# A change to a kernel

A Trainium2 kernel in raw Bass. Each change is traced through the code before it is run; then its result is given, and at the end why.

## The inputs

From the reference program:

~~~python
D_MODEL = 2048
BATCH = 1
SEQ = 256
DEPTH = 2
N_MIXERS = 3
EPS = 1e-6
Q_BLOCK = 128
MLSTM_HEADS = 8
MLSTM_DV = D_MODEL // MLSTM_HEADS
MLSTM_DQK = MLSTM_DV // 2
MLSTM_CHUNK = 128
MLSTM_CONV = 3
MLSTM_QK_CH = 2 * MLSTM_HEADS * MLSTM_DQK
MLSTM_COLS = MLSTM_QK_CH + 2 * MLSTM_HEADS * MLSTM_DV + 4 * MLSTM_HEADS
MLA_HEADS = D_MODEL // 128
MLA_NOPE = 128
MLA_ROPE = 64
MLA_DV = 128
MLA_KV_RANK = 512
ROPE_BASE = 10000.0
MLA_COLS = MLA_HEADS * (MLA_NOPE + MLA_ROPE) + MLA_KV_RANK + MLA_ROPE
DIL_GROUPS = ((128, 1), (512, 4), (2048, 16))
DIL_HEADS = D_MODEL // 256
DIL_DH = 128
DIL_COLS = len(DIL_GROUPS) * 3 * DIL_HEADS * DIL_DH
N_EXPERTS = 16
N_GROUPS = 4
EXPERTS_PER_GROUP = N_EXPERTS // N_GROUPS
TOP_K = 2
D_EXPERT = D_MODEL // 4
kernel_name = "hybrid_mlstm_mla_dilated_moe_encoder"
~~~

The reference program's inputs, by name, type and shape:

~~~text
x: float32 [1, 256, 2048]
norm_mix: float32 [2, 2048]
norm_ffn: float32 [2, 2048]
a_w_in: float32 [1, 2048, 6176]
a_conv_w: float32 [1, 3, 2048]
a_gate_b: float32 [1, 32]
a_out_norm: float32 [1, 2048]
a_w_out: float32 [1, 2048, 2048]
b_w_in: float32 [1, 2048, 3648]
b_kv_norm: float32 [1, 512]
b_w_ukv: float32 [1, 512, 4096]
b_q_norm: float32 [1, 192]
b_k_norm: float32 [1, 192]
b_w_out: float32 [1, 2048, 2048]
c_w_in: float32 [0, 2048, 9216]
c_q_norm: float32 [0, 3, 128]
c_k_norm: float32 [0, 3, 128]
c_w_out: float32 [0, 1024, 2048]
router_w: float32 [2048, 16]
router_b: float32 [16]
moe_w_gate: float32 [2, 16, 2048, 512]
moe_w_up: float32 [2, 16, 2048, 512]
moe_w_down: float32 [2, 16, 512, 2048]
~~~

## The kernel

This version passes the check below. Parts that the changes do not touch are left out, as marked.

~~~python
import concourse.bass as bass
from concourse import mybir
from contextlib import ExitStack
P = 128
D = 2048
SEQ = 256
NT = SEQ // P
DC = D // P
EPS = 1e-6
UNIT_K = 4
UNIT_C = 512
RING = 8
# ... lines 13 to 27 left out
N_EXP = 16
# ... lines 29 to 32 left out
PAIRS = N_EXP // 2
SLOTS = 64
EXTRA = SEQ // SLOTS - 1
OVER_PAIRS = EXTRA * (N_EXP // 2)
PAIR_UNITS = 24
LAYER_PAIRS = PAIRS + OVER_PAIRS
LAYER_GATHERS = LAYER_PAIRS + 1
MIDDLE = PAIRS - 2
C_ID = 0
C_TRI = 128
C_ONE = 256
C_IOTA = 384
C_MASK = 640
C_LT = 896
C_COS = 912
C_SIN = C_COS + 2 * ROPE
C_ALL = C_SIN + 2 * ROPE
MASKED = 1e30
TINY = 1.1754944e-38
V_MIX = 0
V_FFN = 32
V_CONV = 64
V_KV = 112
V_ROWS = 116
V_OUT = 116
V_ALL = 132
U_QK = 0
U_V = U_QK + 16
U_O = U_V + 16
# ... lines 62 to 67 stand in the diff
U_BOUT = U_PAIRS + 5 * (HEADS_B // 2)
# ... lines 69 to 89 stand in the diff
        slots.append(s)
        turns.append(held[s])
    return slots, turns
PLACE, TURN = places()
S_CKV = U_MOE0
S_PAIRS = S_CKV + 4
S_BOUT = S_PAIRS + 5 * (HEADS_B // 2)
S_ALL = S_BOUT + 16
ROW = 40
NORMS = ("n0", "n2")
TURNS = ("h", "n2")
N2_BANKS = (0, 4, 6, 2)
OVER_PE = (("gathered", 4 * OVER_PAIRS + 4), ("a_turned", OVER_PAIRS), ("sel_turned", OVER_PAIRS), ("y_done", 3 * OVER_PAIRS),
           ("scattered", 8 * OVER_PAIRS))
OVER_ACT = (("sig", OVER_PAIRS), ("at_ready", OVER_PAIRS), ("y_ready", 4 * OVER_PAIRS))
OVER_DVE = (("sel_ready", OVER_PAIRS + 1), ("xg_ready", 4 * OVER_PAIRS + 4), ("a_ready", 2 * OVER_PAIRS),
            ("sct_ready", OVER_PAIRS), ("x_added", 8 * OVER_PAIRS), ("y_low", 4 * OVER_PAIRS))
def pair_turn(l, i):
    return LAYER_PAIRS * l + i + (OVER_PAIRS if i >= MIDDLE else 0)
def gather_turn(l, i):
    return LAYER_GATHERS * l + i + (OVER_PAIRS + 1 if i >= MIDDLE else 0)
OUT_BANKS = (((6, 7), (0, 1), (2, 3), (0, 1)), ((6, 7), (4, 5), (1, 3), (0, 2)))
HEAD_ORDER = ((0, 0), (0, 1), (0, 2), (1, 0), (1, 1), (1, 2), (0, 3), (1, 3),
              (2, 0), (2, 1), (2, 2), (2, 3), (3, 0), (3, 1), (3, 2), (3, 3))
OUT_ORDER = ((0, 0), (0, 1), (0, 2), (1, 0), (1, 1), (1, 2), (2, 0), (2, 1),
             (0, 3), (1, 3), (2, 2), (2, 3), (3, 0), (3, 1), (3, 2), (3, 3))
N_PAIR = HEADS_B // 2
class Chain:
    def __init__(self, eng, sem, base=0):
        self.eng, self.sem, self.base, self.n = eng, sem, base, 0
    def __call__(self, ins):
        self.n += 1
        ins.then_inc(self.sem, 1)
        self.eng.wait_ge(self.sem, self.base + self.n)
def trunk(nc, w, out):
# ... lines 125 to 131 left out
    with ctx:
# ... lines 133 to 135 left out
        def sem(name):
            if name not in sems:
                sems[name] = ctx.enter_context(nc.semaphore(name))
            return sems[name]
# ... lines 140 to 142 left out
        def at(name, offset, shape, dt=f32):
            return nc.alloc_sbuf_tensor_at(name, shape, dt, offset=offset)
        def sb(name, shape, dt=f32):
# ... lines 146 to 150 left out
            return at(name, offset, shape, dt)
        X = sb("X", [P, NT, D])
# ... lines 153 to 156 left out
        HI = [sb(f"HI{s}", [P, UNIT_K, UNIT_C], f32r) for s in range(2)]
        OV = [at(f"OV{s}", over_at + s * UNIT_K * UNIT_C * 4, [P, UNIT_K, UNIT_C]) for s in range(4)]
        OVER_DOUBLE = [at(f"OVD{s}", over_at + 2 * s * UNIT_K * UNIT_C * 4, [P, 2, UNIT_K, UNIT_C]) for s in range(2)]
        WIDE_DOUBLE = at("WIDED", over_at - 2 * UNIT_K * UNIT_C * 4, [P, 2, UNIT_K, UNIT_C])
        DOUBLE = {}
        ring, LO = [], []
        for s in range(RING):
            here = top[0]
            if s % 2 == 0:
                DOUBLE[s] = at(f"DOUBLE{s}", here, [P, 2, UNIT_K, UNIT_C])
            ring.append(sb(f"ring{s}", [P, UNIT_K, UNIT_C]))
            LO.append(at(f"LO{s}", here, [P, UNIT_K, UNIT_C], f32r))
        DOUBLE[RING + 2], DOUBLE[RING + 4], DOUBLE[RING + 6] = OVER_DOUBLE[1], WIDE_DOUBLE, OVER_DOUBLE[0]
        CON = sb("CON", [P, C_ALL])
# ... lines 171 to 183 left out
        SSB = sb("SSB", [P, NT, D // UNIT_C])
        TRI_R, ONE_R = (sb(f"{n}_R", [P, P], f32r) for n in ("TRI", "ONE"))
        PS = ctx.enter_context(nc.psum_tensor("PS", [P, 8, 512], f32))
        IDENT = CON[:, C_ID:C_ID + P]
        TRI = CON[:, C_TRI:C_TRI + P]
        ONES = CON[:, C_ONE:C_ONE + P]
        AREA_W = 13760
        area_at = top[0]
        AREA = sb("AREA", [P, AREA_W])
        WGP = [at(f"WG_{n}", area_at + 4 * a, [P, DC, P], f32r) for n, a in (("hi", 4096), ("lo", 6144))]
        WKRP = [at(f"WKR_{n}", area_at + 4 * a, [P, DC, ROPE], f32r) for n, a in (("hi", 10680), ("lo", 11704))]
        CKH = at("CKH", area_at + 4 * 11704, [P, RC, SEQ], f32r)
        CKL = at("CKL", area_at + 4 * 12728, [P, RC, SEQ], f32r)
        def carve(whole, limit, sizes):
            at_, views = 0, {}
            for name, shape in sizes:
# ... lines 200 to 202 left out
                v = whole[:, at_:at_ + n]
# ... lines 204 to 212 left out
        a_ = carve(AREA, AREA_W, [
            ("QKT", (DC, SEQ)), ("VA", (NT, HEADS_A, VW)), ("R", (SEQ,)), ("COLT", (8, ROW)), ("MP", (8,)),
            ("RSEL", (2, 2 * SEQ)), ("KW", (2, P)), ("CS", (2, VW)), ("Z", (2, SEQ)),
            ("NS", (4, VW)), ("DEN", (8,)), ("DT", (2, SEQ)), ("OGS", (NT, UNIT_C))])
        a_["WG"] = a_["RSEL"][:, 0, :].rearrange("p (c n) -> p c n", c=DC)
        a_["T"] = a_["OGS"]
        HTH = at("HTH", area_at, [P, DC, SEQ], f32r)
        HTL = at("HTL", area_at + 4 * DC * SEQ, [P, NT, HEADS_A // 2, 2 * VW], f32r)
        RS = [at(f"RS_{n}", area_at + 4 * (8808 + SEQ * 2 * n), [P, 2 * SEQ], f32r) for n in range(2)]
        XT0 = at("XT0", over_at, [P, DC, SEQ])
        a_.update(carve(XNF, 2 * D, [
            ("PAD", (2, SEQ + 2)), ("CT", (2, SEQ)), ("SGC", (2, SEQ)), ("LI", (SEQ,)),
            ("LF", (SEQ,)), ("T1", (SEQ,)), ("T2", (SEQ,)), ("B", (SEQ,)), ("RQ", (4, SEQ))]))
        b_ = carve(AREA, 11704, [
            ("OT", (DC, SEQ)), ("KVP", (2 * NT, UNIT_C)), ("QP", (NT, PAIR_Q)), ("QG", (DQ_B,)), ("KG", (DQ_B,)),
            ("KR", (NT, ROPE)), ("KRT", (NT, ROPE)), ("KRR", (NT, ROPE)), ("SS", (8,)), ("RT", (8,)), ("RN", (8,)),
            ("HB", (3072,))])
        b_.update(carve(AREA, DC * SEQ, [("CKV", (NT, RANK)), ("FREE", (DC, ROPE)), ("T", (2, 512)), ("JUNK", (RANK,))]))
        b_["WKR"] = AREA[:, 9656:10680].rearrange("p (c n) -> p c n", c=DC)
        b_["T4"] = AREA[:, 4608:6656].rearrange("p (a b) -> p a b", a=4)
        KRX = AREA[0:ROPE, 7424:7680]
        XNT = XNF.rearrange("p (n a b) -> p n a b", n=8, a=4)
        DIAG = a_["R"].rearrange("p (t c) -> p t c", t=NT)
        SQUARE = a_["QKT"].rearrange("p a b -> p (a b)")[:, 0:D]
        def gate_types(v, y):
            return v.rearrange("p c (y d h) -> p c y d h", y=2, d=2)[:, :, y, :, 0:HEADS_A]
        HB = [XNF[:, 0:3072], b_["HB"]]
        SQ = XNF[:, 3072:4096]
        m_ = carve(AREA, 9104, [
            ("XT", (DC, SEQ)), ("SEL", (2, P)), ("SELG", (2, P)), ("XG", (DC, P)), ("SIG", (F,)), ("A", (F,)),
            ("AT", (FC, P)), ("GP", (NT, 2)), ("GS", (1,)),
            ("SC", (NT, N_EXP)), ("SR", (NT, N_EXP)), ("GATE", (NT, N_EXP)),
# ... lines 245 to 250 stand in the diff
        XTF = (XT0, m_["XT"])
        def head_slots(v, g, cols):
            return v[:, :, :].rearrange("p (y s) n -> p s y n", y=2)[:, 2 * g:2 * g + 2, :, cols]
        def pair_slots(v):
            return v.rearrange("p (s y n) -> p s y n", s=2, y=2)
        rows_ = carve(AREA, AREA_W, [("ROWS", (P,)), ("ROWS2", (P,))])
        ROWS, ROWS2 = rows_["ROWS"], rows_["ROWS2"][0:16, :]
        def hb(p, at, shape):
            n = 1
            for s in shape:
                n *= s
            v = HB[p][:, at:at + n]
            if len(shape) == 2:
                v = v.rearrange("p (a b) -> p a b", a=shape[0])
            if len(shape) == 3:
                v = v.rearrange("p (a b c) -> p a b c", a=shape[0], b=shape[1])
            return v
        QN = [hb(0, 256 * p, (NT, NOPE)) for p in range(2)]
        KN = [hb(0, 512 + 256 * p, (NT, NOPE)) for p in range(2)]
        RQ_, RK_, ROT, ROS = (hb(0, 1024 + 256 * n, (NT, 2, ROPE)) for n in range(4))
        QKN = [hb(0, 2048 + 512 * p, (512,)) for p in range(2)]
        QKR = hb(1, 0, (512,))
        PR = [hb(1, 512 + 512 * p, (2, SEQ)) for p in range(2)]
        PT = [hb(1, 1536 + 512 * p, (2, SEQ)) for p in range(2)]
        def pair_sums(a, g):
            return SMA[:, a, :].rearrange("p (t h) -> p t h", t=NT)[:, :, 2 * g:2 * g + 2]
        def vec(at, n=1):
            return VEC[:, ds(at, n)]
        def vec4(at):
            return VEC[:, at:at + 4].unsqueeze(2).broadcast_to([P, 4, P])
        def ps4(bank):
            return PS[:, bank, :].rearrange("p (a b) -> p a b", a=4)
        def unit_arrived(eng, u):
            eng.wait_ge(sem(f"unit_loaded_{PLACE[u]}"), 16 * TURN[u])
        def flat(v):
            return v[:, :, :].rearrange("p k c -> p (k c)")
        def flat4(v):
            return v[:, :, :, :].rearrange("p h k c -> p (h k c)")
        def in_double(u):
            return DOUBLE[PLACE[u] // 2 * 2][:, PLACE[u] % 2, :, :]
        def gate_rows(layer):
            return (w[n][layer].rearrange("e (q p k) f -> e q p (k f)", p=P, k=2 * UNIT_K)
                    for n in ("moe_w_gate", "moe_w_up"))
        def down_rows(layer):
            return w["moe_w_down"][layer].rearrange("e (c p k) d -> e c p (k d)", p=P, k=2)
        def half(v, k):
            return v[:, UNIT_K * UNIT_C * k:UNIT_K * UNIT_C * (k + 1)]
        def expert_sources(wg, wu, wd, i):
            for q in range(2):
                for m in (wg, wu):
                    for e in range(2):
                        yield m[2 * i + e, q]
            for c in range(2):
                for e in range(2):
                    yield wd[2 * i + e, c]
        def stream(s):
            return s if s < S_CKV else s - S_CKV + U_CKV
        def width(s):
            return PAIR_Q if S_PAIRS <= s < S_BOUT and (s - S_PAIRS) % 5 < 4 else UNIT_C
        block = ctx.enter_context(nc.Block())
        @block.sync
        def _(sp):
# ... lines 313 to 319 stand in the diff
                sp.dma_start(flat(slot) if len(src.shape) == 2 else slot[:, :, 0:src.shape[-1]], src)\
                    .then_inc(sem(f"unit_loaded_{PLACE[u]}"), 16)
            def matrix(base, view, blocks, first_col):
                def body(i):
                    for n in range(8):
                        c = first_col + UNIT_C * (2 * i + n // 4)
                        unit(base + n, view[n % 4][:, :, ds(c, UNIT_C)], i)
                if base == 0:
                    body(0)
                    small_loads()
                    base, first_col, blocks = base + 8, first_col + 2 * UNIT_C, blocks - 2
                if blocks == 2:
                    body(0)
                else:
                    with sp.Fori(0, blocks // 2) as i:
                        body(i)
            def k_view(m):
                return m.rearrange("(q k p) c -> q p k c", p=P, k=UNIT_K)
            def experts(layer, base):
# ... lines 339 to 375 stand in the diff
                sp.dma_start(CON[:, C_TRI:C_ALL], w["consts"][:, C_TRI:C_ALL]).then_inc(sem("tables_loaded"), 16)
                sp.dma_start(RW[:, :, :], w["router_w"].rearrange("(c p) n -> p c n", p=P)).then_inc(sem("router_loaded"), 16)
                sp.dma_start(RB[:, :], w["router_b"].rearrange("(a n) -> a n", a=1).broadcast_to([P, N_EXP]))\
                    .then_inc(sem("router_loaded"), 16)
                sp.wait_ge(sem("wg_zeroed"), 3)
                for d in range(2):
                    for y in range(2):
                        sp.dma_start(GBC[32 * d:32 * d + HEADS_A, y:y + 1],
                                     w["a_gate_b"][0, (2 * d + y) * HEADS_A:(2 * d + y + 1) * HEADS_A]
                                     .rearrange("(h a) -> h a", a=1)).then_inc(sem("gate_bias"), 16)
            for t in range(NT):
                sp.dma_start(X[:, t, :], w["x"][0, t * P:(t + 1) * P, :]).then_inc(sem(f"x_loaded_{t}"), 16)
            a_in = k_view(w["a_w_in"][0])
            matrix(U_QK, a_in, 4, 0)
            matrix(U_V, a_in, 4, QK_CH)
            matrix(U_O, a_in, 4, QK_CH + D)
            a_out = k_view(w["a_w_out"][0])
            for n, (b, k) in enumerate(HEAD_ORDER):
                unit(U_AOUT + n, a_out[k][:, :, ds(UNIT_C * b, UNIT_C)])
            experts(0, U_MOE0)
# ... lines 396 to 402 stand in the diff
            for i in range(HEADS_B // 2):
                for n in range(4):
                    unit(U_PAIRS + 5 * i + n, b_in[n][:, :, i * PAIR_Q:(i + 1) * PAIR_Q])
                if i == 0:
                    sp.wait_ge(sem("x_final"), 8)
                    sp.dma_start(b_["QG"], w["b_q_norm"].broadcast_to([P, DQ_B])).then_inc(sem("qk_gains"), 16)
                    sp.dma_start(b_["KG"], w["b_k_norm"].broadcast_to([P, DQ_B])).then_inc(sem("qk_gains"), 16)
                unit(U_PAIRS + 5 * i + 4, ukv[:, :, i * UNIT_C:(i + 1) * UNIT_C])
            b_out = k_view(w["b_w_out"][0])
            for n, (b, k) in enumerate(OUT_ORDER):
                unit(U_BOUT + n, b_out[k][:, :, ds(UNIT_C * b, UNIT_C)])
            experts(1, U_MOE1)
            for d in range(4):
                sp.wait_ge(sem("x_final"), 8 + 2 * d + 2)
                cols = slice(UNIT_C * d, UNIT_C * (d + 1))
                sp.dma_start(out.rearrange("b (t p) d -> p (b t) d", p=P)[:, :, cols], X[:, :, cols]).then_inc(sem("stored"), 16)
            sp.wait_ge(sem("stored"), 16 * 4)
        @block.gpsimd
        def _(pool):
            pool.dma_start(VFF[:, :, :].rearrange("p l (q k) -> p l q k", k=2 * UNIT_K),
                           w["norm_ffn"].rearrange("l (q p k) -> p l q k", p=P, k=2 * UNIT_K)).then_inc(sem("gains_loaded"), 16)
            for part in WGP:
                pool.memset(part[:, :, :].bitcast(f32), 0.0).then_inc(sem("wg_zeroed"), 1)
            pool.memset(GBC[:, :], 0.0).then_inc(sem("wg_zeroed"), 1)
            for g in range(4):
# ... lines 428 to 435 left out
            for l in range(2):
# ... lines 437 to 449 left out
                wg, wu = gate_rows(l)
                wd = down_rows(l)
                with pool.If(flag > 0):
                    with pool.Fori(0, EXTRA) as q:
                        with pool.Fori(0, PAIRS) as i:
                            j = q * PAIRS + i
                            whole = list(expert_sources(wg, wu, wd, i))
                            srcs = [half(whole[2 * b + e], k) for b in range(PAIR_UNITS // 4) for k in range(2) for e in range(2)]
                            for n, src in enumerate(srcs):
                                pool.wait_ge(sem(f"over_free_{l}"), j * PAIR_UNITS + n + 1)
                                pool.sem_inc(sem("over_turns"), 1)
                                pool.dma_start(flat(OV[n % 4]), src).then_inc(sem(f"over_loaded_{l}_{n % 4}"), 16)
                    pool.wait_ge(sem(f"over_free_{l}"), 4 + OVER_PAIRS * PAIR_UNITS)
                pool.sem_inc(sem("over_done"), 1)
        @block.tensor
        def _(pe):
            used = sem("unit_used")
            def turn_tokens(v, g, t, bank):
                for k in range(4):
                    c = 4 * g + k
                    last = pe.transpose(PS[:, bank, k * P:(k + 1) * P], v[:, t, c * P:(c + 1) * P], IDENT)
                last.then_inc(sem("turned"), 1)
            def three(out, l, r, first, last):
                pe.matmul(out, l[0], r[0], start=first, stop=False)
                pe.matmul(out, l[0], r[1], start=False, stop=False)
                return pe.matmul(out, l[1], r[0], start=False, stop=last)
            def token_unit(s, banks, lhs, k0, first, last, by_block=False, tokens=None, weights_first=False):
                n = width(s)
                high, low = HI[s % 2], LO[PLACE[stream(s)]]
# ... lines 479 to 484 left out
                for blocks in ([0], [1]) if by_block else ([0, 1],):
                    for p, (part, weights, what) in enumerate(passes):
# ... lines 487 to 490 left out
                        for kk in range(UNIT_K):
                            for t in blocks:
                                mm = pe.matmul(PS[:, banks[t], 0:n], lhs(k0 + kk, t)[part], weights[:, kk, 0:n],
                                               start=first and kk == 0 and p == 0, stop=last and kk == UNIT_K - 1 and p == 2)
                    if by_block and blocks == [0]:
                        mm.then_inc(sem("first_block"), 1)
                mm.then_inc(used, 1)
# ... lines 498 to 504 left out
            def router_side(l, free, before):
                def turn(b):
                    for t in range(NT):
                        pe.wait_ge(sem(free), before + 2 * b + t + 1)
                        for k in range(4):
                            c = 4 * b + k
                            last = pe.transpose(PS[:, 4 + t, k * P:(k + 1) * P], X[:, t, c * P:(c + 1) * P], IDENT)
                        last.then_inc(sem("x_turned"), 1)
                def logits(b):
# ... lines 514 to 519 left out
                return turn, logits
# ... lines 521 to 526 left out
            for n in range(8):
# ... lines 528 to 532 left out
                for k in range(4):
                    c = 4 * g + k
                    last = pe.transpose(PS[:, n, k * P:(k + 1) * P], X[:, t, c * P:(c + 1) * P], IDENT)
                last.then_inc(sem("x0_turned"), 1)
            def spread_roots():
                pe.wait_ge(sem("tables_loaded"), 16)
                pe.wait_ge(sem("diag_ready"), 1)
                for t in range(NT):
                    last = pe.matmul(PS[:, 7, t * P:(t + 1) * P], ONES, DIAG[:, t, :], start=True, stop=True)
                last.then_inc(sem("roots_spread"), 1)
            for b in range(4):
                for n in range(4):
# ... lines 545 to 550 left out
                    for p, (weights, tokens) in enumerate(((HI[u % 2], XTH), (HI[u % 2], XTL), (LO[PLACE[u]], XTH))):
# ... lines 552 to 556 left out
                        for ch in range(4):
                            if b >= 2 and n == 0 and p == 0:
                                pe.wait_ge(sem("qk_free"), 4 * (b - 2) + ch + 1)
                            for kk in range(UNIT_K):
                                k = UNIT_K * n + kk
                                last = pe.matmul(PS[:, 4 * (b % 2) + ch, 0:SEQ], weights[:, kk, ch * P:(ch + 1) * P],
                                                 tokens[:, k, :], start=k == 0 and p == 0, stop=k == DC - 1 and p == 2)
                    last.then_inc(used, 1)
                    if b == 0 and n == 2:
                        spread_roots()
            def v_block(b):
# ... lines 568 to 571 left out
                for n in range(4):
                    token_unit(U_V + 4 * b + n, (2 * (b % 2), 2 * (b % 2) + 1), XTP, UNIT_K * n, n == 0, n == 3)
# ... lines 574 to 590 left out
            for h in range(HEADS_A):
                def o_unit(n):
# ... lines 593 to 596 left out
                    token_unit(u, (6, 7), XTP, UNIT_K * q, q == 0, q == 3)
# ... lines 598 to 607 left out
                else:
                    pe.wait_ge(sem("v_free"), 2 * (D // UNIT_C))
# ... lines 610 to 640 left out
            def head_unit(k):
                b, n = HEAD_ORDER[k]
                token_unit(U_AOUT + k, OUT_BANKS[0][b], HTP, UNIT_K * n, n == 0, n == 3, k == 15, chunks("h", n))
            turn, logits = router_side(0, "aout_free", 0)
            pe.wait_ge(sem("router_loaded"), 32)
            pe.wait_ge(sem("o_free"), 2 + HEADS_A)
            for k in range(3):
                head_unit(k)
            pe.wait_ge(sem("intra_ready"), 4 * HEADS_A)
            pe.wait_ge(sem("inter_read"), HEADS_A)
            for t in range(NT):
                pe.wait_ge(sem("xn_ready"), 7 + t)
                turn_tokens(XN, 3, t, 2 + t)
            for k in range(3, 8):
                head_unit(k)
            turn(0)
            pe.wait_ge(sem("xt_tmp"), 8)
            head_unit(8)
            logits(0)
            turn(1)
            head_unit(9)
            logits(1)
            head_unit(10)
            head_unit(11)
            pe.wait_ge(sem("aout_free"), 4)
            head_unit(12)
            turn(2)
            head_unit(13)
            logits(2)
            head_unit(14)
            head_unit(15)
            turn(3)
            logits(3).then_inc(sem("logits"), 1)
            def route(l):
                pe.wait_ge(sem("mask_ready"), l + 1)
                pe.matmul(PS[:, 1, 0:N_EXP], TRI_R[:, :], MK[:, 0, :], start=True, stop=True)
                pe.matmul(PS[:, 1, N_EXP:2 * N_EXP], ONE_R[:, :], MK[:, 0, :], start=True, stop=False)
                pe.matmul(PS[:, 1, N_EXP:2 * N_EXP], TRI_R[:, :], MK[:, 1, :], start=False, stop=True)\
                    .then_inc(sem("positions"), 1)
                pe.matmul(PS[:, 5, 0:N_EXP], ONE_R[:, :], MK[:, 0, :], start=True, stop=False)
                pe.matmul(PS[:, 5, 0:N_EXP], ONE_R[:, :], MK[:, 1, :], start=False, stop=True)\
                    .then_inc(sem("counts"), 1)
            def turn_final(g):
                for t in range(NT):
                    pe.wait_ge(sem("x_final"), 2 * g + t + 1)
                    turn_tokens(X, g, t, N2_BANKS[g] + t)
            def experts(l, base):
                def order(n):
                    return n // 4 * 4 + 2 * (n % 2) + n // 2 % 2
                def gather(m, j, groups=range(4), first=False):
                    pe.wait_ge(sem(m + "sel_ready"), j + 1)
                    for g in groups:
                        bank = 2 + g % 2
                        if first:
                            pe.wait_ge(sem("xn_ffn"), 8 * l + NT * (g + 1))
                        if g >= 2:
                            pe.wait_ge(sem(m + "xg_ready"), 4 * j + g - 1)
                        for k in range(4):
                            c = 4 * g + k
                            for t in range(NT):
                                last = pe.matmul(PS[:, bank, k * P:(k + 1) * P], XN[:, t, c * P:(c + 1) * P],
                                                 m_["SEL"][:, t, :], start=(t == 0), stop=(t == NT - 1))
                        last.then_inc(sem(m + "gathered"), 1)
                def scatter(m, j, d, final=False):
                    pe.wait_ge(sem(m + "y_low"), 4 * j + d + 1)
                    for t in range(NT):
                        if d > 0 and final:
                            pe.wait_ge(sem("x_final"), 8 * l + 2 * d + t - 1)
                        elif d > 0:
                            pe.wait_ge(sem(m + "x_added"), 8 * (j - l) + 2 * d + t - 1)
                        pe.matmul(PS[:, 2 + t, :], SCT[:, t * P:(t + 1) * P], YH[:, d, :], start=True, stop=False)
                        pe.matmul(PS[:, 2 + t, :], SCT[:, t * P:(t + 1) * P], YL[:, d, :], start=False, stop=True)\
# ... lines 713 to 719 stand in the diff
                    if not first:
                        pe.wait_ge(sem(m + "xg_ready"), 4 * g + 4)
                    for q in range(2):
                        if first:
                            gather(m, g, (2 * q, 2 * q + 1), True)
                        for up in range(2):
                            for k in range(2):
                                if first and up == 0:
                                    pe.wait_ge(sem(m + "xg_ready"), 4 * g + 2 * q + k + 1)
                                units = [8 * q + 4 * up + 2 * e + k for e in range(2)]
                                for n in units:
                                    arrived(n)
                                for kk in range(UNIT_K):
                                    c = 8 * q + UNIT_K * k + kk
                                    for e in range(2):
                                        last = pe.matmul(PS[64 * e:64 * e + 64, up, :], m_["XG"][:, c, 64 * e:64 * e + 64],
                                                         slot(units[e])[:, kk, :], start=(c == 0), stop=(c == DC - 1))
                                        if kk == UNIT_K - 1:
                                            finished(last, units[e])
                                if k == 0 and prev and (following or 2 * q + up < 3):
                                    scatter(m, j - 1, 2 * q + up)
                    if following:
                        if prev:
                            pe.wait_ge(sem(m + "x_added"), 8 * (j - l))
                        gather(m, following)
                    elif prev:
                        scatter(m, j - 1, 3)
                    pe.wait_ge(sem(m + "a_ready"), 2 * j + 2)
# ... lines 748 to 757 left out
                    for c in range(FC):
                        units = [16 + 4 * (c // 2) + 2 * e + c % 2 for e in range(2)]
                        for n in units:
                            arrived(n)
                        for d in range(4):
                            if c == 0 and d == 2:
                                pe.wait_ge(sem(m + "sct_ready"), j + 1)
                            for e in range(2):
                                last = pe.matmul(PS[64 * e:64 * e + 64, 4 + d, :], m_["AT"][:, c, 64 * e:64 * e + 64],
                                                 slot(units[e])[:, d, :], start=(c == 0), stop=(c == FC - 1))
                                if d == 3:
                                    finished(last, units[e])
                            if c == FC - 1 and d < 3:
                                last.then_inc(sem(m + "y_done"), 1)
                    if following:
                        pe.wait_ge(sem(m + "xg_ready"), 4 * following + 4)
                m = "m_"
                def overflow():
                    with pe.Fori(0, EXTRA) as q:
                        with pe.Fori(0, PAIRS) as i:
                            k = q * PAIRS + i
                            j, g = k + MIDDLE + LAYER_PAIRS * l, k + MIDDLE + 1 + LAYER_GATHERS * l
                            for d in range(4):
                                scatter(m, j - 1, d)
                            pe.wait_ge(sem(m + "x_added"), 8 * (j - l))
                            gather(m, g)
                            pair(m, j, g, 0, lambda n: pe.wait_ge(sem(f"over_loaded_{l}_{order(n) % 4}"),
                                                                  16 * (PAIR_UNITS // 4) * k + 16 * (order(n) // 4 + 1)),
                                 lambda n: OV[order(n) % 4], sem(f"over_free_{l}"), False, False)
                    gather(m, gather_turn(l, MIDDLE))
# ... lines 788 to 794 stand in the diff
                            overflow()
                        with pe.Else():
                            pe.drain()
                            for name, total in OVER_PE:
                                pe.sem_inc(sem(m + name), total)
                    if i == MIDDLE - 1:
                        flag = pe.value_load(FLAG[0:1, l:l + 1], min_val=0, max_val=1)
                    last_one = i == PAIRS - 1
                    ahead = 0 if last_one else LAYER_GATHERS * l + i + 1 if i < MIDDLE else gather_turn(l, i + 1)
                    pair(m, pair_turn(l, i), gather_turn(l, i), ahead, arrived, lambda n: in_double(u0 + n), used, True,
                         i > 0, i == 0)
                for d in range(4):
                    scatter(m, pair_turn(l, PAIRS - 1), d, True)
                    if l == 0 and d in (1, 2):
                        turn_final(d - 1)
            route(0)
            experts(0, U_MOE0)
            for n in range(4):
                token_unit(S_CKV + n, (0, 1), XTP, UNIT_K * n, n == 0, n == 3, False, chunks("n2", n), True)
                if n < 2:
                    turn_final(n + 2)
            pe.wait_ge(sem("few_lo"), 2)
            for k in range(DC):
                last = three(PS[0:ROPE, 4, 0:SEQ], [v[:, k, :] for v in WKRP], (XTH[:, k, :], XTL[:, k, :]),
                             k == 0, k == DC - 1)
            last.then_inc(sem("krope_done"), 1)
            def q_unit(i, n):
                if n == 0 and i:
                    pe.wait_ge(sem("q_read"), 2 * i)
                token_unit(S_PAIRS + 5 * i + n, (6, 7), XTP, UNIT_K * n, n == 0, n == 3)
# ... lines 825 to 828 left out
            def out_unit(k):
                b, n = OUT_ORDER[k]
                token_unit(S_BOUT + k, OUT_BANKS[1][b], XTP, UNIT_K * n, n == 0, n == 3, k == 15, ("ot_hi", "ot_ready", n + 1))
# ... lines 832 to 904 left out
            turn, logits = router_side(1, "bout_free", 0)
# ... lines 906 to 924 left out
            for b in range(3):
                turn(b)
                out_unit(12 + b)
                logits(b)
            out_unit(15)
            turn(3)
            logits(3).then_inc(sem("logits"), 1)
            route(1)
            experts(1, U_MOE1)
        @block.scalar
        def _(act):
# ... lines 936 to 942 left out
            def high(s):
# ... lines 944 to 946 left out
                    act.wait_ge(sem("unit_used"), stream(s - 2) + 1)
                act.activation(HI[s % 2][:, :, 0:n], ring[PLACE[u]][:, :, 0:n], ACT.Copy).then_inc(sem("hi_ready"), 1)
# ... lines 949 to 958 left out
            for t in range(NT):
# ... lines 960 to 962 left out
                act.activation(SQUARE, X[:, t, :], ACT.Square, accum_out=SSQ[:, t:t + 1]).then_inc(sem("squares"), 1)
# ... lines 964 to 984 left out
                act.wait_ge(sem("unit_used"), U_V + 4 * b + 4)
# ... lines 986 to 1042 left out
                    act.wait_ge(sem("unit_used"), u + 2)
# ... lines 1044 to 1054 left out
            high(U_AOUT + 1)
            high(U_AOUT + 2)
            head_roots(3)
            high(U_AOUT + 3)
            high(U_AOUT + 4)
            high_heads(3)
            def squares(l, free, before, b):
                for t in range(NT):
                    act.wait_ge(sem(free), before + 2 * b + t + 1)
                    xs = (slice(None), t, slice(UNIT_C * b, UNIT_C * (b + 1)))
                    act.activation(XN[xs], X[xs], ACT.Square, accum_out=SSB[:, t, b:b + 1])\
# ... lines 1066 to 1072 left out
            for n in range(5, 16):
                high(U_AOUT + n)
# ... lines 1075 to 1085 left out
            def experts(l, base):
                act.wait_ge(sem("logits"), l + 1)
# ... lines 1088 to 1091 left out
                for g in range(4):
                    q, k = g // 2, UNIT_K * (g % 2)
                    for t in range(NT):
                        act.activation(XN[:, t, UNIT_C * g:UNIT_C * (g + 1)].rearrange("p (k j) -> p k j", k=UNIT_K),
                                       X[:, t, :].rearrange("p (q j k) -> p q k j", q=2, k=2 * UNIT_K)[:, q, k:k + UNIT_K, :],
# ... lines 1097 to 1111 left out
                def main(i, j):
                    pair("m_", j, lambda n: act.wait_ge(sem("unit_used"), base + PAIR_UNITS * i + n))
# ... lines 1114 to 1116 left out
                with act.If(flag > 0):
                    with act.Fori(0, EXTRA) as q:
                        with act.Fori(0, PAIRS) as i:
                            k = q * PAIRS + i
                            pair("m_", k + MIDDLE + LAYER_PAIRS * l,
                                 lambda n: act.wait_ge(sem(f"over_free_{l}"), 4 + PAIR_UNITS * k + n))
# ... lines 1123 to 1126 left out
                for i in range(MIDDLE, PAIRS):
                    main(i, pair_turn(l, i))
            experts(0, U_MOE0)
# ... lines 1130 to 1145 left out
            act.wait_ge(sem("unit_used"), U_CKV + 4)
# ... lines 1147 to 1164 left out
                act.wait_ge(sem("unit_used"), U_PAIRS + 5 * i + 4)
# ... lines 1166 to 1171 left out
                act.wait_ge(sem("unit_used"), U_PAIRS + 5 * i + 5)
# ... lines 1173 to 1249 left out
            experts(1, U_MOE1)
        @block.vector
        def _(dve):
# ... lines 1253 to 1258 left out
            def low(s):
                u, n = stream(s), width(s)
                dve.wait_ge(sem("hi_ready"), s + 1)
                tt(LO[PLACE[u]][:, :, 0:n], ring[PLACE[u]][:, :, 0:n], HI[s % 2][:, :, 0:n], ALU.subtract)\
# ... lines 1263 to 1301 left out
                dve.wait_ge(sem("unit_used"), U_QK + 4 * (c // 4) + 4)
# ... lines 1303 to 1347 left out
            def one(v, d, at):
                rows = slice(0, 32) if d == 0 else slice(32, ROW)
                return v[rows, at:at + 1]
# ... lines 1351 to 1361 left out
            for d, at in ((0, P - 1), (1, P)):
                tt(one(MP, d, 0), one(B, d, at), one(R, d, at), ALU.add)
                last = ts(one(MP, d, 1), one(R, d, at), -1.0, None, ALU.mult)
# ... lines 1365 to 1402 left out
            dve.tensor_copy(ONES_R[0:ROW, :], ONES[0:ROW, :])
            dve.tensor_copy(TRI_R[:, :], TRI)
            dve.tensor_copy(ONE_R[:, :], ONES)
            stage(0)
            low(U_O)
            for h in range(HEADS_A):
# ... lines 1409 to 1439 left out
                if h == HEADS_A - 1:
                    low(U_AOUT + 1)
# ... lines 1442 to 1462 left out
            low(U_AOUT + 2)
            scale_heads(3)
            low(U_AOUT + 3)
            heads_turned(3, (2, 3))
            def add(l, free, until, b):
                for t in range(NT):
# ... lines 1469 to 1471 left out
                        dve.wait_ge(sem("unit_used"), until)
                    xs = X[:, t, UNIT_C * b:UNIT_C * (b + 1)]
                    tt(xs, PS[:, OUT_BANKS[l][b][t], :], xs, ALU.add).then_inc(sem(free), 1)
            def columns(l, gain, b):
# ... lines 1476 to 1479 left out
            def rooted(n, out):
                dve.wait_ge(sem("square_parts"), 8 * (n + 1))
                link(red(SSQ[:, 0:2], SSB[:, :, :], AX.X, ALU.add))
# ... lines 1483 to 1485 left out
            def route(l):
# ... lines 1487 to 1499 left out
                link(red(G3, G2.rearrange("p (a i) -> p a i", i=4), AX.X, ALU.add))
                link(stt(G5, G3, 1.5, SR.rearrange("p t e -> p (t e)"), ALU.is_lt, ALU.mult))
                link(red(G6[:, 0:8], G5.rearrange("p (a i) -> p a i", i=4), AX.X, ALU.add))
# ... lines 1503 to 1508 left out
                link(red(G6[:, 8:16], G2[:, 0:32].rearrange("p (a i) -> p a i", i=4), AX.X, ALU.add))
# ... lines 1510 to 1514 left out
                link(red(G5[:, 0:2], GATE, AX.X, ALU.add))
# ... lines 1516 to 1520 left out
            def counted(l):
                G5 = m_["G5"]
                dve.wait_ge(sem("counts"), l + 1)
                link(red(G5[:, 4:5], PS[:, 5, 0:N_EXP], AX.X, ALU.max))
                ts(FLAG[:, l:l + 1], G5[:, 4:5], float(SLOTS), None, ALU.is_gt).then_inc(sem("routed"), 1)
                dve.wait_ge(sem("routed"), l + 1)
            def experts(l):
                SEL, SELG, KEY, GATE = m_["SEL"], m_["SELG"], m_["KEY"], m_["GATE"]
                def chosen(out, i, first):
                    shape = [P, NT, 2, SLOTS]
                    slots = CON[:, ds(C_IOTA + first, SLOTS)].unsqueeze(1).unsqueeze(1).broadcast_to(shape)
                    return tt(out.rearrange("p t (e s) -> p t e s", e=2), slots,
                              KEY[:, :, ds(2 * i, 2)].unsqueeze(3).broadcast_to(shape), ALU.is_equal)
                def select(m, i, first):
                    chosen(SEL, i, first).then_inc(sem(m + "sel_ready"), 1)
                def select_again(m, j, i, first):
                    chosen(SELG, i, first)
                    dve.tensor_copy(m_["GP"], GATE[:, :, ds(2 * i, 2)])
                def add_block(m, j, d, counted):
                    for t in range(NT):
                        dve.wait_ge(sem(m + "scattered"), 8 * j + 2 * d + t + 1)
                        xs = X[:, t, d * UNIT_C:(d + 1) * UNIT_C]
# ... lines 1543 to 1552 left out
                def pair(m, j, following, ahead, products, prev, i, first):
                    select_again(m, j, i, first)
                    if following:
                        select(m, i + 1, first)
# ... lines 1557 to 1567 left out
                    elif prev:
# ... lines 1569 to 1578 left out
                base = (U_MOE0, U_MOE1)[l]
# ... lines 1580 to 1583 left out
                def main(i, j, following, ahead, prev):
                    pair(m, j, following, lambda: ahead, lambda n: dve.wait_ge(sem("unit_used"), base + PAIR_UNITS * i + n), prev, i, 0)
# ... lines 1586 to 1589 left out
                with dve.If(flag > 0):
                    dve.drain().then_inc(sem(f"over_free_{l}"), 4)
                    with dve.Fori(0, EXTRA) as q:
                        with dve.Fori(0, PAIRS) as i:
                            k = q * PAIRS + i
# ... lines 1595 to 1599 left out
                            pair(m, j, False, None, lambda n: dve.wait_ge(sem(f"over_free_{l}"), 4 + PAIR_UNITS * k + n), False, i, start)
# ... lines 1601 to 1606 left out
                for i in range(MIDDLE, PAIRS):
                    main(i, pair_turn(l, i), i < PAIRS - 1, gather_turn(l, i + 1), True)
                for d in range(4):
                    add_block(m, pair_turn(l, PAIRS - 1), d, "x_final")
# ... lines 1611 to 1617 left out
            for n in range(4, 8):
                low(U_AOUT + n)
            add(0, "aout_free", U_AOUT + 7, 0)
            low(U_AOUT + 8)
            add(0, "aout_free", U_AOUT + 8, 1)
            columns(0, V_FFN, 0)
            low(U_AOUT + 9)
            columns(0, V_FFN, 1)
            for n in range(10, 14):
                low(U_AOUT + n)
            add(0, "aout_free", U_AOUT + 12, 2)
            low(U_AOUT + 14)
            columns(0, V_FFN, 2)
            low(U_AOUT + 15)
            add(0, "aout_free", U_AOUT + 16, 3)
            columns(0, V_FFN, 3)
# ... lines 1634 to 1653 left out
            for t in range(NT):
                link(tt(b_["JUNK"][:, 0:RANK], CKV[:, t, :], CKV[:, t, :], ALU.mult))
                link(red(SSQ[:, t:t + 1], b_["JUNK"][:, 0:RANK], AX.X, ALU.add))
# ... lines 1657 to 1675 left out
            link(red(MPB[:, 0:2], KRR, AX.X, ALU.add))
# ... lines 1677 to 1681 left out
            def q_sums(i):
# ... lines 1683 to 1685 left out
                link(red(SS[:, 0:4], SQ[:, 0:NT * PAIR_Q].rearrange("p (a c) -> p a c", a=4), AX.X, ALU.add))
            def k_sums(i):
# ... lines 1688 to 1692 left out
                link(red(SS[:, 4:8], SQ[:, 0:4 * NOPE].rearrange("p (a c) -> p a c", a=4), AX.X, ALU.add))
# ... lines 1694 to 1724 left out
            def maxima(i):
                for p in range(2):
                    dve.wait_ge(sem("scores_b"), 2 * i + p + 1)
                    red(SM[:, p, 0:2], PS[:, 2 * p:2 * p + 2, 0:SEQ], AX.X, ALU.max,
# ... lines 1729 to 1770 left out
            columns(1, V_FFN + 16, 0)
            add(1, "bout_free", U_BOUT + 12, 2)
            low(S_BOUT + 13)
            columns(1, V_FFN + 16, 1)
            low(S_BOUT + 14)
            columns(1, V_FFN + 16, 2)
            low(S_BOUT + 15)
            add(1, "bout_free", U_BOUT + 16, 3)
            columns(1, V_FFN + 16, 3)
# ... lines 1780 to 1815 left out
~~~

## The check

Each version is built for the chip and then run in the instruction-level simulator with its race detector on. The run must end, and the outputs must be finite and agree with the reference within bounds. A version can fail by a data race, a semaphore race, a deadlock, NaN or inf, wrong values, a read of memory that it has not written, or a refusal by the build. The simulator fills memory that was never written with NaN and refuses most reads of bytes that still belong to an earlier tile.

## Change 1, to the kernel above

~~~diff
--- before.py
+++ after.py
@@ -62,6 +62,8 @@
 U_AOUT = U_O + 16
 U_MOE0 = U_AOUT + 16
 WIDE = 2 * RING
+ONCE = 2
+EARLY = WIDE + ONCE
 HALVES = 4
 U_CKV = U_MOE0 + PAIRS * PAIR_UNITS
 U_PAIRS = U_CKV + 4
@@ -69,21 +71,25 @@
 U_MOE1 = U_BOUT + 16
 PAIR_Q = 2 * DQ_B
 U_ALL = U_MOE1 + PAIRS * PAIR_UNITS
+SINGLES = ({6, 7, 10, 11, 18, 19, 20, 21}, {6, 7, 10, 11, 12, 13, 16, 17, 18, 19, 20, 21})
+def expert(u):
+    return U_MOE0 <= u < U_CKV or u >= U_MOE1
+def split(u):
+    k, singles = (u - U_MOE0, SINGLES[0]) if u < U_CKV else (u - U_MOE1, SINGLES[1])
+    return expert(u) and (k in singles or k >= PAIRS * PAIR_UNITS - HALVES)
 def places():
-    slots, turns, held = [], [], [0] * WIDE
-    def expert(u):
-        return U_MOE0 <= u < U_CKV or u >= U_MOE1
-    def split(u):
-        return any(end - HALVES <= u < end for end in (U_CKV, U_ALL))
+    slots, turns, held = [], [], [0] * EARLY
+    def seat(k):
+        return k if k < WIDE - ONCE else k + ONCE if k < WIDE else (k - ONCE) % WIDE
     for u in range(U_ALL):
         if u < U_MOE0:
             s = u % RING
         elif u < U_CKV:
-            s = (u - U_MOE0) % WIDE
+            s = seat(u - U_MOE0)
         elif u < U_MOE1:
             s = (u - U_CKV) % RING
         else:
-            k = (u - U_MOE1) % WIDE
+            k = seat(u - U_MOE1)
             s = (k + U_MOE1 - U_CKV) % RING if k < RING else k
         if not expert(u) or s % 2 == 0 or split(u):
             held[s] += 1
@@ -245,6 +251,7 @@
             ("KEY", (NT, N_EXP)), ("G1", (NT * 4 * N_EXP,)), ("G2", (NT * 4 * N_EXP,)),
             ("G3", (NT * N_EXP,)), ("G4", (NT * N_EXP,)), ("G5", (NT * N_EXP,)), ("G6", (NT * N_EXP,))])
         DOUBLE[RING] = at(f"DOUBLE{RING}", area_at + 4 * 9664, [P, 2, UNIT_K, UNIT_C])
+        DOUBLE[WIDE] = at(f"DOUBLE{WIDE}", area_at, [P, 2, UNIT_K, UNIT_C])
         YH, YL = (at(f"Y_{n}", area_at + 4 * a, [P, 4, UNIT_C], f32r) for n, a in (("hi", 0), ("lo", 2048)))
         SCT = at("SCT", area_at + 4 * 9392, [P, SEQ], f32r)
         MK = at("MK", area_at + 4 * 9104, [P, NT, N_EXP], f32r)
@@ -313,7 +320,7 @@
             used = sem("unit_used")
             def unit(u, src, i=0):
                 if U_CKV <= u < U_CKV + RING:
-                    sp.wait_ge(used, u - WIDE + 1)
+                    sp.wait_ge(used, u - WIDE + ONCE + 1)
                 elif u >= RING:
                     sp.wait_ge(used, u - RING + 1 + 8 * i)
                 slot = ring[PLACE[u]]
@@ -339,37 +346,68 @@
                 wg, wu = gate_rows(layer)
                 wd = down_rows(layer)
                 def room(u):
-                    if u - base >= WIDE:
-                        sp.wait_ge(used, u - WIDE + 2)
-                    elif u - base < RING:
+                    if u - base >= EARLY:
+                        sp.wait_ge(used, u - EARLY + 2)
+                    else:
                         sp.wait_ge(used, u - RING + 2)
-                    elif u - base > RING:
-                        sp.wait_ge(used, base)
-                        if layer == 0 and u - base == RING + 6:
-                            sp.wait_ge(sem("logits"), 1)
                 def double(u, src):
-                    room(u)
                     sp.dma_start(flat4(DOUBLE[PLACE[u]]), src).then_inc(sem(f"unit_loaded_{PLACE[u]}"), 16)
+                def single(u, src):
+                    sp.dma_start(in_double(u).rearrange("p k c -> p (k c)"), half(src, u % 2))\
+                        .then_inc(sem(f"unit_loaded_{PLACE[u]}"), 16)
+                first = list(expert_sources(wg, wu, wd, 0))
+                def early(k):
+                    double(base + k, first[k // 2])
+                def early_half(k):
+                    single(base + k, first[k // 2])
                 if layer == 0:
+                    sp.wait_ge(used, U_AOUT)
+                    early(12)
                     sp.wait_ge(sem("xt_ready"), 8)
+                    early(8)
                 else:
                     sp.wait_ge(sem("ot_ready"), 4)
-                double(base + RING, list(expert_sources(wg, wu, wd, 0))[RING // 2])
+                    early(8)
+                for k in (0, 2, 4):
+                    room(base + k)
+                    early(k)
+                if layer:
+                    early_half(12)
+                    early_half(16)
+                sp.wait_ge(used, base - 1)
+                early_half(6)
+                early_half(10)
+                sp.wait_ge(used, base)
+                early_half(7)
+                early_half(11)
+                if layer == 0:
+                    early(14)
+                    sp.wait_ge(sem("logits"), 1)
+                    early(16)
+                else:
+                    early_half(13)
+                    early_half(17)
+                    sp.wait_ge(sem("logits"), 2)
+                    early(14)
+                for n, k in enumerate((18, 20, 19, 21)):
+                    sp.wait_ge(used, base + n + 1)
+                    early_half(k)
                 for i in range(PAIRS):
                     if i == MIDDLE:
                         sp.wait_ge(sem("over_done"), layer + 1)
                     srcs = list(expert_sources(wg, wu, wd, i))
                     whole = srcs if i < PAIRS - 1 else srcs[:-HALVES // 2]
                     for n, src in enumerate(whole):
-                        if i or 2 * n != RING:
-                            double(base + PAIR_UNITS * i + 2 * n, src)
+                        u = base + PAIR_UNITS * i + 2 * n
+                        if u - base >= EARLY + 4:
+                            room(u)
+                            double(u, src)
                 u = base + PAIRS * PAIR_UNITS - HALVES
                 for k in range(2):
                     for e in range(2):
                         if k == 0:
                             room(u + 2 * e)
-                        sp.dma_start(DOUBLE[PLACE[u + 2 * e]][:, k, :, :].rearrange("p k c -> p (k c)"), half(srcs[-2 + e], k))\
-                            .then_inc(sem(f"unit_loaded_{PLACE[u + 2 * e + k]}"), 16)
+                        single(u + 2 * e + k, srcs[-2 + e])
             def small_loads():
                 sp.dma_start(a_["WG"], w["a_w_in"][0].rearrange("(c p) n -> p c n", p=P)[:, :, QK_CH + 2 * D:])\
                     .then_inc(sem("wg_loaded"), 16)
@@ -396,7 +434,7 @@
             b_in = k_view(w["b_w_in"][0])
             for n in range(4):
                 unit(U_CKV + n, b_in[n][:, :, Q_COLS:Q_COLS + RANK])
-            sp.wait_ge(used, U_CKV - WIDE + RING + 2)
+            sp.wait_ge(used, U_CKV - WIDE + RING + ONCE + 2)
             sp.dma_start(b_["WKR"], w["b_w_in"][0].rearrange("(c p) n -> p c n", p=P)[:, :, Q_COLS + RANK:])\
                 .then_inc(sem("wkr_loaded"), 16)
             ukv = w["b_w_ukv"][0].rearrange("(k p) c -> p k c", p=P)
@@ -713,7 +751,7 @@
                             .then_inc(sem(m + "scattered"), 1)
                 def pair(m, j, g, following, arrived, slot, consumed, whole, prev, first=False):
                     def finished(mm, n):
-                        if not whole:
+                        if not whole or (first and n < 4):
                             mm.then_inc(consumed, 1)
                         elif n % 2:
                             mm.then_inc(consumed, 2)
@@ -788,7 +826,7 @@
                 for i in range(PAIRS):
                     u0 = base + PAIR_UNITS * i
                     def arrived(n):
-                        if n % 2 == 0 or (i == PAIRS - 1 and n >= PAIR_UNITS - HALVES):
+                        if n % 2 == 0 or split(u0 + n):
                             unit_arrived(pe, u0 + n)
                     if i == MIDDLE:
                         with pe.If(flag > 0):
~~~

### Trace

1. The diff, hunk by hunk.
 - Constants: `ONCE = 2`, `EARLY = 18`.
 - `places()`: 18 slots through `seat`; `split` now uses `SINGLES`, which changes `TURN`.
 - SBUF: `DOUBLE[WIDE]` at `area_at`, 4096 floats.
 - `unit`: the wait for U_CKV..U_CKV+7 becomes `u - WIDE + ONCE + 1`.
 - sync `experts`: `room` compares with and subtracts `EARLY`; a hand-ordered prefix of `early`/`early_half` loads; the general loop starts at `EARLY + 4`; the tail uses `single`.
 - WKR wait: plus `ONCE`.
 - PE `finished`: single increments of `unit_used` for n < 4 when `first`.
 - PE `arrived`: waits on every `split` unit.

2. Numbers. U_AOUT = 48, U_MOE0 = 64, U_CKV = 256, U_PAIRS = 260, U_BOUT = 300, U_MOE1 = 316, U_ALL = 508. With k = u - base, `seat` gives k 0..13 -> 0..13; 14,15 -> 16,17; 16,17 -> 14,15; 18..31 -> 0..13; 32,33 -> 14,15; 34 -> 0. Slots 16 and 17 are held once per layer. From k = 16 on the period is 16. The distance to the previous holder is 18 for k = 18..31 and 16 for every k >= 32.

3. The increments of `unit_used`. In `pair`, units go as `8 * q + 4 * up + 2 * e + k`: 0,2,1,3, 4,6,5,7, and so on. For the first pair n < 4 gives one each, so the count is base+1..base+4 after 0, 2, 1, 3. The prefix loop pairs k = 18,20,19,21 with `used >= base + 1..4`. Their slots 0,2,1,3 were held by 0,2,1,3, exactly the units consumed at those counts. The total stays at 4, so later counts do not shift. In layer 1, slots below 8 are rotated to (k+4)%8, but k = 18 and k = 0 rotate alike: `k < RING` is tested on the seat. That prefix closes.

4. Are turns consistent with the number of DMAs? Layer 0 `SINGLES[0]` holds 6,7,10,11,18..21. The prefix sends halves for 6,10,7,11,18,20,19,21 and doubles for 12,8,0,2,4,14,16. Together that covers 0..21. Layer 1 sends 8,0,2,4,14 as doubles and 12,16,6,10,7,11,13,17,18,20,19,21 as halves, matching `SINGLES[1]`. The loop starts at `u - base >= 22`. `arrived` waits on every even unit and on split odd ones. No load is missing.

5. `U_CKV` reuse. u = 256 takes slot 0. The last layer 0 holder has (k-2)%16 == 0, k = 178, u = 242. The wait is `u - WIDE + ONCE + 1` = 243, enough under pairwise counting: 242's partner 243 lies in the same pair of increments. For u = 263, slot 7, the holder is 249 and the wait is 250. In the down part of the last pair, units come as 16,18,17,19,20,22,21,23, and +2 lands at odd n, so count 250 is reached with 249 consumed. This closes.

6. `DOUBLE[WIDE]` lies over AREA floats 0..4095, shared with `YH`/`YL` and `m_["XT"]`. In layer 0, `early(14)` follows `sp.wait_ge(used, base)`, after the last reader of `HTH`, the out units. In layer 1 it follows `logits >= 2`, after the router reads `m_["XT"]`. Y of pair 0 is derived from down products, which PE issues after units 14 and 15. The exact Y-writing lines are left out, but their data depends on `y_done`. No fault appears here.

7. `room` in the steady loop. It now reads
 `if u - base >= EARLY: sp.wait_ge(used, u - EARLY + 2)`, which is used >= base + k - 16.
 First trip, k = 22: slot 4, previous holders 4 and 5, needed base + 6, since both halves must be consumed. The wait is base + 6. Good.
 k = 30: slots 12 and 13, holders 12 and 13, needed base + 14; the wait is base + 14. Good.
 k = 32: slots 14 and 15, holders 16 and 17 (step 2). Needed: base + 18. The wait is base + 16.
 Does count 16 cover units 16 and 17? Units 12,14,13,15 close q = 1, up = 1, and `finished` on n = 15 brings the count to 16. The down loop then takes c = 0: 16,18 and c = 1: 17,19. Unit 17 raises the count to 18. So at 16 PE has not read 16 or 17.

8. Could another wait hold k = 32 back? The loop is `room(u); double(u, src)`. k = 32 is i = 1, n = 4. The `over_done` wait comes only at i == MIDDLE = 6, and earlier sync waits concern lower counts (`base + 4`, `logits`). Nothing orders the k = 32 DMA after the reads of k = 16. On the PE side, `pe.wait_ge(sem(m + "a_ready"), 2 * j + 2)` and, for the first pair, the gather for `following` stand between unit 15 and unit 16, so the overwriting DMA gets extra time. It writes `DOUBLE[14]` = `OVER_DOUBLE[0]`, the 16 KiB that unit 16's matmul reads through `in_double`.

9. Two more consequences. The k = 16 DMA itself is not known complete at count 16, as PE waits on its slot only at unit 16; so two DMAs may write the same bytes unordered. The Trainium skill's DMA page says DMAs from one queue are not ordered in completion and only the completion semaphore orders them. Both also increment `unit_loaded_14`, so the count for k = 16 could be met by a mix; that is a companion symptom of the same missing order.

10. A middle trip, k = 98: slot (96)%16 = 0, previous holder 82, needed base + 84, wait base + 82. The same shortfall of two recurs on every double from k = 32 to the end, and in layer 1. For the tail `room(u + 2 * e)`, k = 188: slot 10, holder 172, needed 174, wait 172: short as well.

11. Left unresolved: `early(12)` after `used >= U_AOUT` and the layer 1 halves 12 and 16, issued before the out units end, write memory below and at `over_at` whose other names stand in lines left out. They cannot be judged from print, and the finding does not need them.

12. Weighing. The hand-ordered prefix, turns, tail counts and CKV handover agree. The steady-state wait uses the 18-slot distance although the rotation is 16 slots after slots 16 and 17 retire. From k = 32 the load may overwrite a double unit that TensorE has not finished reading, on every schedule unordered. The forecast is a data race on SBUF slot 14 in layer 0, met ahead of wrong values; the semaphore mix on `unit_loaded_14` is the rival label.

Verdict before the run: it fails with a data race (chance of passing: 4 in 100).

### Result

The version failed with a data race.

~~~text
RaceCondition: Single-core race (core 0)
WRITE(OVD0_59) without proper synchronization with prior op WRITE(OVD0_59) that updates unit_loaded_14 to 16, but this WRITE only waited on unit_loaded_14 >= 0. Both are SDMA packets (numbered per (queue, engine) ring, over the whole run, in the order their producers registered them): prior is packets on HWDGE queue of SP (qSPDynamicHW) engines 0,1,2,3,4,5,6,7,8,9,10,11,12,13,14,15 (#84 on engine 0); current is packets on HWDGE queue of SP (qSPDynamicHW) engines 0,1,2,3,4,5,6,7,8,9,10,11,12,13,14,15 (#94 on engine 0): same ring (engine 0), but no packet from #84 up to (not including) #94 carri [cut]
Prior Instruction I-367 :  SP DMACopy wait:S[logits]>=1 out=[dt.float32@OVD0_59_set:[[4096, 128], [1, 4096]]] in=[dt.float32@in_moe_w_down_set:[[4096, 128], [1, 4096]]] queue=qSPDynamicHW mode=Copy oob_is_err=True cce_op=AluOpType.bypass single_packet=False ant_dge_precooked=True  update:S[unit_loaded_14]+=16
Current Instruction I-387 :  SP DMACopy wait:S[unit_used]>=80 out=[dt.float32@OVD0_59_set:[[4096, 128], [1, 4096]]] in=[dt.float32@in_moe_w_gate_set+2621440:[[4096, 128], [1, 4096]]] queue=qSPDynamicHW mode=Copy oob_is_err=True cce_op=AluOpType.bypass single_packet=False ant_dge_precooked=True  update:S[unit_loaded_14]+=16
~~~

## Trying a fix

Steps 7 to 9 found it. Prior I-367 (`logits` >= 1) is `early(16)`; current I-387 waits on `unit_used` >= 80, which is `U_MOE0 + 16`, for k = 32 into the same `OVD0`. From k = 32 `room` must use distance `WIDE`; the cut tail is not needed.

~~~diff
--- before.py
+++ after.py
@@ -348,5 +348,5 @@
                 def room(u):
                     if u - base >= EARLY:
-                        sp.wait_ge(used, u - EARLY + 2)
+                        sp.wait_ge(used, u - (EARLY if u - base < 2 * WIDE else WIDE) + 2)
                     else:
                         sp.wait_ge(used, u - RING + 2)
~~~

For k = 22 to 30 the wait is unchanged and exact. At k = 32 it becomes base + 18, reached when unit 17 finishes, and PE waited for the load of 16 before that. Tail k = 188 gets base + 174. No deadlock follows, since those counts need only units loaded earlier. The handover to `U_CKV` already fits. The risk left is a second race in the early loads into slots 12, 14 and 16, whose other users are partly left out. Chance of passing: 85 in 100.

The patched version passed the check.

The patched version passed, which confirms the wait of base + 18 at k = 32 and the simulator found no second race in the early loads; it was not run on a chip. The patch cures the fault and adds no more order than the reuse of a pair of units needs. It keeps the extra slots and the early loads of the change. The one line also mends the tail, since `room(u + 2 * e)` uses it.

## Why change 1 failed

The rule is in the code: the wait before a load must subtract the distance to the slot's previous holder, which is 18 units for k = 18 to 31 and 16 from k = 32 on. Before the change, `u - WIDE + 2` matched `% WIDE` throughout.

A chip is exposed too (not run). The Trainium skill's DMA page says that a later DMA on the same queue may write before an earlier one has finished writing, so the kernel has to order them through the completion semaphore. Units 16 and 17 may also still be unread when k = 32 overwrites them.

The trace in hindsight. The forecast was right. Step 7 decided it: at k = 32 the wait is base + 16 while base + 18 is needed. Step 9 reached the exact pair of the message, the k = 16 load against the k = 32 load, though step 12 put the overwritten read first. One detail is false: step 8, "the 16 KiB that unit 16's matmul reads"; unit 16 reads one 8 KiB half through `in_double`, unit 17 the other. Step 12 is also wrong to list the "tail counts" among what agrees: step 10 had shown the tail wait at k = 188 to be short by two. The other counts recompute, among them 243, 250, k = 98 and k = 188. The semaphore mix on `unit_loaded_14` is gone in the patched version, since its k = 32 load waits for count 82. Steps 6 and 11 rested partly on left-out lines; the patched version keeps those early loads and passes, in the simulator only.

To carry over. When a slot rotation gains extra slots that are used only once, compute the previous holder for the first unit after they retire, and compare it with the reuse wait. That wait must follow the last read of every old unit that the load overwrites; where the reader waited for the old load, it also proves that this load landed.
